# A change to a kernel

A Trainium2 kernel in Tile. Each change is traced through the code before it is run; then its result is given, and at the end why.

## The inputs

From the reference program:

~~~python
D_MODEL = 1024
BATCH = 1
SEQ = 2048
DEPTH = 1
CHUNK = 64
D_MLSTM = D_MODEL // 2
D_POOL = D_MODEL - D_MLSTM
N_HEADS = 4
HEAD_DIM = D_MLSTM // N_HEADS
CONV_WIDTH = 4
POOL_WINDOWS = (2, 4, 8, 16)
N_POOL_GROUPS = len(POOL_WINDOWS)
POOL_GROUP_DIM = D_POOL // N_POOL_GROUPS
N_EXPERT_GROUPS = 4
EXPERTS_PER_GROUP = 8
N_EXPERTS = N_EXPERT_GROUPS * EXPERTS_PER_GROUP
TOP_K = 2
D_EXPERT = D_MODEL // 2
MOE_BLOCK = 128
EPS = 1e-6
COL_U = 0
COL_V = COL_U + D_MLSTM
COL_O = COL_V + D_MLSTM
COL_I = COL_O + D_MLSTM
COL_F = COL_I + N_HEADS
COL_P = COL_F + N_HEADS
IN_COLS = COL_P + D_POOL
kernel_name = "hybrid_mlstm_pool_hmoe_block"
_drawn_inputs = setup_inputs
def setup_inputs(seed: int = 0) -> dict:
    key = jax.random.key(seed)
    ks = jax.random.split(key, 28)
    L = DEPTH
    def nrm(k, shape, scale):
        return jax.random.normal(k, shape, jnp.float32) * scale
    return {
        'x': nrm(ks[0], (BATCH, SEQ, D_MODEL), 1.0),
        'c': nrm(ks[1], (BATCH, D_MODEL), 1.0),
        'ada_w': nrm(ks[2], (L, D_MODEL, 6 * D_MODEL), D_MODEL ** -0.5),
        'ada_b': nrm(ks[3], (L, 6 * D_MODEL), 0.02),
        'norm1_g': 1.0 + nrm(ks[4], (L, D_MODEL), 0.02),
        'w_in': nrm(ks[5], (L, D_MODEL, IN_COLS), D_MODEL ** -0.5),
        'conv_w': nrm(ks[6], (L, CONV_WIDTH, D_MLSTM), CONV_WIDTH ** -0.5),
        'conv_b': nrm(ks[7], (L, D_MLSTM), 0.02),
        'w_q': nrm(ks[8], (L, N_HEADS, HEAD_DIM, HEAD_DIM), HEAD_DIM ** -0.5),
        'w_k': nrm(ks[9], (L, N_HEADS, HEAD_DIM, HEAD_DIM), HEAD_DIM ** -0.5),
        'b_igate': nrm(ks[10], (L, N_HEADS), 0.1),
        'b_fgate': jnp.linspace(3.0, 6.0, N_HEADS, dtype=jnp.float32)[None, :] + nrm(ks[11], (L, N_HEADS), 0.1),
        'mlstm_norm_g': 1.0 + nrm(ks[12], (L, D_MLSTM), 0.02),
        'mlstm_skip': 1.0 + nrm(ks[13], (L, D_MLSTM), 0.1),
        'w_pool': nrm(ks[14], (L, N_POOL_GROUPS, POOL_GROUP_DIM, POOL_GROUP_DIM), POOL_GROUP_DIM ** -0.5),
        'b_pool': nrm(ks[15], (L, D_POOL), 0.02),
        'pool_scale': 1.0 + nrm(ks[16], (L, D_POOL), 0.1),
        'w_out': nrm(ks[17], (L, D_MODEL, D_MODEL), D_MODEL ** -0.5),
        'norm2_g': 1.0 + nrm(ks[18], (L, D_MODEL), 0.02),
        'w_router_group': nrm(ks[19], (L, D_MODEL, N_EXPERT_GROUPS), D_MODEL ** -0.5),
        'b_router_group': nrm(ks[20], (L, N_EXPERT_GROUPS), 0.01),
        'w_router_expert': nrm(ks[21], (L, D_MODEL, N_EXPERTS), D_MODEL ** -0.5),
        'b_router_expert': nrm(ks[22], (L, N_EXPERTS), 0.01),
        'w_expert_gate': nrm(ks[23], (L, N_EXPERTS, D_MODEL, D_EXPERT), D_MODEL ** -0.5),
        'w_expert_up': nrm(ks[24], (L, N_EXPERTS, D_MODEL, D_EXPERT), D_MODEL ** -0.5),
        'w_expert_down': nrm(ks[25], (L, N_EXPERTS, D_EXPERT, D_MODEL), D_EXPERT ** -0.5),
        'final_g': 1.0 + nrm(ks[26], (D_MODEL,), 0.02),
    }
def setup_inputs(seed=0):
    import zlib
    import numpy as np
    out = dict(_drawn_inputs(seed))
    spreads = {}
    factors = {'b_igate': 200.0,
     'mlstm_norm_g': 3.791,
     'b_pool': 3.513,
     'b_router_group': 14.089,
     'b_router_expert': 15.047,
     'final_g': 21.64,
     'norm2_g': 2.682}
    for name, (base, spread) in spreads.items():
        noise = np.random.default_rng([zlib.crc32(name.encode()), seed]).standard_normal(out[name].shape)
        drawn = base * np.exp(spread * noise) if base else spread * noise
        out[name] = jnp.asarray(drawn.astype(out[name].dtype))
    for name, factor in factors.items():
        out[name] = (out[name] * factor).astype(out[name].dtype)
    return out
~~~

## The kernel

This version passes the check below. Parts that the changes do not touch are left out, as marked.

~~~python
from contextlib import ExitStack
import concourse.bass as bass
import concourse.tile as tile
from concourse import mybir
from concourse.bass import ds
from concourse._compat import with_exitstack
F32 = mybir.dt.float32
F32R = mybir.dt.float32r
BF16 = mybir.dt.bfloat16
I32 = mybir.dt.int32
AF = mybir.ActivationFunctionType
OP = mybir.AluOpType
# ... lines 13 to 15 left out
P = 128
T = 2048
D = 1024
# ... lines 19 to 22 left out
NE = 32
# ... lines 24 to 30 left out
CAP = T
# ... lines 32 to 35 left out
NB = 3
SF = 2
SR = P // 2
# ... lines 39 to 41 left out
def row_ap(ap, n, parts=P):
    return bass.AP(tensor=ap.tensor, offset=ap.offset, ap=[[0, parts], [1, n]])
@with_exitstack
def body(ctx, tc, x, c, ada_w, ada_b, norm1_g, w_in, conv_w, conv_b, w_q, w_k, b_igate, b_fgate,
         mlstm_norm_g, mlstm_skip, w_pool, b_pool, pool_scale, w_out, norm2_g, w_rg, b_rg, w_re, b_re,
         w_eg, w_eu, w_ed, final_g, out):
    nc = tc.nc
    V, S, G, PE, SP = nc.vector, nc.scalar, nc.gpsimd, nc.tensor, nc.sync
# ... lines 50 to 54 left out
    table = dram.tile([NE * CAP, 2], F32, name="table")
    const = ctx.enter_context(tc.tile_pool(name="const", bufs=1))
# ... lines 57 to 63 left out
    G.iota(base_e, pattern=[[CAP, NE]], base=0, channel_multiplier=0, allow_small_or_imprecise_dtypes=True)
    carry = const.tile([P, NE], F32, name="carry")
    V.memset(carry, 0.0)
    slots = const.tile([P, NB, 2, NE], F32, name="slots")
    gts = [slots[:, b, 1, :] for b in range(NB)]
    gix = [const.tile([P, NE], I32, name=f"gix{b}") for b in range(NB)]
    six = [const.tile([P, NE], I32, name=f"six{b}") for b in range(NB)]
    lim = const.tile([P, NE], F32, name="lim")
    pay_l = const.tile([P, 2, 2, 2], F32, name="pay_l")
    si_l = const.tile([P, 2, 2], I32, name="si_l")
    place = const.tile([NE, NB, NE], F32, name="place")
# ... lines 75 to 82 stand in the diff
            G.iota(place[:, b, at], pattern=[[step, n]], base=first_rank, channel_multiplier=0,
                   allow_small_or_imprecise_dtypes=True)
    def full_at(q):
        return rank_at[q] < N_FULL
    def half_at(q):
        return N_FULL <= rank_at[q] < N_FULL + N_HALF
    def open_at(q):
        return q != NE - 1 and (rank_at[q] < OPEN_HALF or N_FULL + N_HALF <= rank_at[q] < OPEN_NONE or q < SF)
    ecol = const.tile([P, 1], F32, name="ecol")
    G.iota(ecol, pattern=[[0, 1]], base=0, channel_multiplier=1, allow_small_or_imprecise_dtypes=True)
    def indices(b, cols, pin=lambda i: i):
        tok = slots[:, b, 0, cols]
        pin(V.tensor_scalar(gix[b][:, cols], tok, float(T - 1), None, op0=OP.min))
# ... lines 96 to 99 left out
    cnts = const.tile([P, NE], F32, name="cnts")
    last_scatter = []
    def rsqrt(pool, v, shape, name, pin=lambda i: i):
# ... lines 103 to 105 left out
        for _ in range(3):
# ... lines 107 to 114 left out
    with ExitStack() as actx:
# ... lines 116 to 132 left out
        first(SP.dma_start(cc, c.rearrange("b (p j) -> p (b j)", p=P)))
# ... lines 134 to 147 left out
        def ada_sum(six, a, slow=False):
            for j in range(KT):
                w = wk.tile([P, D], F32, name="adaw", tag="x1", bufs=NT)
                first(SP.dma_start(w, aw[:, j, six * D:(six + 1) * D]))
# ... lines 152 to 171 left out
        def ada_row(six, dst, g, slow=False):
            yield from ada_sum(six, dst, slow)
            for _ in range(6 if slow else 0):
                yield
            for hf in range(2):
                s = slice(hf * 512, hf * 512 + 512)
                b = wk.tile([P, 512], F32, name="adab", tag="xrh", bufs=3)
                SP.dma_start(b, row_ap(ada_b[0, six * D + hf * 512:six * D + hf * 512 + 512], 512))
# ... lines 180 to 182 left out
                if g is not None:
                    gr = wk.tile([P, 512], F32, name="adag", tag="z", bufs=1)
                    SP.dma_start(gr, row_ap(g[hf * 512:hf * 512 + 512], 512))
                    V.scalar_tensor_tensor(dst[:, s], dst[:, s], 1.0, gr, op0=OP.add, op1=OP.mult)
                yield
        def ada_rest():
# ... lines 189 to 192 left out
            SP.dma_start(modd[0:1, :], A2[0:1, :])
            yield from ada_row(3, B2, None, True)
            SP.dma_start(modd[1:2, :], B2[0:1, :])
            gate_f = wk.tile([P, D], F32, name="gate_f", tag="h2T", bufs=1)
            yield from ada_row(5, gate_f, None, True)
            SP.dma_start(gfd, gate_f[0:1, :])
            yield
        xqs = {}
        def load_x(ch):
            if ch >= NC:
                return
            for t in range(NT):
                xq = wk.tile([P, D], F32, name="xq", bufs=NT)
                r = (ch * NT + t) * P
                first(SP.dma_start(xq, x2[r:r + P, :]))
# ... lines 208 to 217 left out
        hhs = [hx.tile([P, KT // 2, CH], F32R, name="hh", tag="h", bufs=4) for _ in range(2)]
        hls = [hx.tile([P, KT // 2, CH], F32R, name="hl", tag="h", bufs=4) for _ in range(2)]
# ... lines 220 to 226 left out
        def unit_list(ch):
# ... lines 228 to 234 left out
            for _ in groups(ch):
# ... lines 236 to 240 left out
        def fetch(spec):
            kind, g, kh = spec
            ks = slice(kh * HK, (kh + 1) * HK)
            if kind == "w":
                raw = hx.tile([P, 2, 512], F32, name="wraw", tag=f"wraw{pos[0] % 2}")
                SP.dma_start(raw, w_out[0, kh * 2 * P:(kh + 1) * 2 * P, g * 512:g * 512 + 512]
                             .rearrange("(i p) n -> p i n", p=P))
            else:
# ... lines 249 to 251 left out
                first(SP.dma_start(raw[:, :, 0:256], wi[:, ks, c0:c0 + 256]))
                if w == 264:
                    G.tensor_copy(raw[:, :, 256:264], wif[:, ks, :])
            raw_q.append((raw, spec[0] == "w" and pos[0] >= len(specs) - 16 and pos[0] % 2 == 1))
        def prepare():
# ... lines 257 to 261 left out
            unit_q.append((hi, lo))
# ... lines 263 to 286 left out
        def in_v(ch, vh, ifc):
            w = 264 if vh == 0 else 256
            pb = [big([P, w]) for _ in range(NT)]
# ... lines 290 to 302 left out
        def in_w(evac):
            pb = [big([P, CH]) for _ in range(2)]
# ... lines 305 to 323 left out
        def out_w(ch, hf, tiles, ss, need_y):
            cs = slice(hf * 512, hf * 512 + 512)
            t0, nt = tiles[0], len(tiles)
            tk = slice(t0 * P, (t0 + nt) * P)
            pb = [big([P, 512]) for _ in tiles]
            for n, kk in enumerate((2, 3, 0, 1)):
# ... lines 330 to 333 left out
                for i in range(2):
# ... lines 335 to 339 left out
                    ys.append((yh, yl))
# ... lines 341 to 350 left out
            for t in tiles:
                r = (ch * NT + t) * P
                xr = wk.tile([P, 512], F32, name="xrh", bufs=3)
                SP.dma_start(xr, x2[r:r + P, cs])
# ... lines 355 to 359 left out
                if hf:
                    SP.dma_start(acc[r:r + P, :], x1)
# ... lines 362 to 364 left out
        def make_hT(ch):
# ... lines 366 to 388 left out
            for j in range(KT):
# ... lines 390 to 396 left out
                else:
                    hf = uc[:, j, :] if j < NH else pt[:, j - NH, HALO:HALO + CH]
                    first(S.activation(hf, p_, AF.Copy, scale=A1[:, j:j + 1]))
                    hfs.append(hf)
# ... lines 401 to 463 left out
        def mlstm(ch, res):
            late = None
            for t in range(NT):
# ... lines 467 to 530 left out
                late = mlstm_end(t, cols, nus, den, ssq)
# ... lines 532 to 646 left out
        def route(ch, lg, tiles):
# ... lines 648 to 706 left out
            def scatter():
                for t in range(nt):
                    for i in range(2):
                        st = G.indirect_dma_start(out=table[:, :], out_offset=bass.IndirectOffsetOnAxis(
                            ap=si[:, i, t:t + 1], axis=0), in_=pay[:, t, i, :], in_offset=None)
                        for q in scats:
                            tc.declare_no_dep(st.ins, q.ins, reason="each slot has one assignment")
                        scats.append(st)
                    yield
            yield
            if last:
                last_scatter.append(scatter())
            else:
                yield from scatter()
        def table_slots():
            tab = table.rearrange("(e b p) k -> b e (p k)", b=CAP // P, p=P)
            tb = wk.tile([NB * SF, 2 * P], F32, name="tb", tag="t2k", bufs=2)
            for b in range(NB):
                SP.dma_start(tb[b * SF:(b + 1) * SF, :], tab[b][0:SF])
            yield
            for _ in range(6):
                yield
            tp = sm([P, 2, NB * SF])
            for i in range(2):
                PE.transpose(tp[:, i, :], tb[:, i::2], ident[:NB * SF, :NB * SF])
            V.tensor_copy(slots[:, :, :, 0:SF], tp.rearrange("p v (b e) -> p b v e", b=NB))
            yield
        sums = []
        def to_slots(oh, rank, pay, nt, last):
            n = 2 * nt
            rk = rank.rearrange("p i t -> p (i t)")
            ov = wk.tile([P, 2, nt, 2, SF], F32, name="ov", tag="bcs", bufs=2)
            for i in range(2):
                V.scalar_tensor_tensor(ov[:, i, :, 0, :], bc(pay[:, :, i, 0:1], [P, nt, SF]), -2.0 * T,
                                       oh[:, i, :, 0:SF], op0=OP.add, op1=OP.mult)
                V.tensor_tensor(ov[:, i, :, 1, :], bc(pay[:, :, i, 1:2], [P, nt, SF]), oh[:, i, :, 0:SF], op=OP.mult)
            of = ov.rearrange("p i t v e -> p (i t) (v e)")
            po = sm([P, NB, 2, SF])
            for b in range(NB):
                rb = rk
                if b:
                    rb = small.tile([P, n], F32, name="rb", bufs=2)
                    V.tensor_scalar(rb, rk, -float(b * P), None, op0=OP.add)
# ... lines 750 to 754 left out
                if last:
                    V.tensor_tensor(slots[:, b, :, 0:SF], po[:, b], slots[:, b, :, 0:SF], op=OP.add)
                    indices(b, slice(0, SF))
            if not last:
                sums.append(po)
# ... lines 760 to 780 left out
        def dense(gen, every=1):
            n = 0
            for _ in gen:
# ... lines 784 to 790 left out
        for _ in range(KT):
            next(a1)
        for _ in range(3):
            next(b1)
        for _ in a1:
            pass
        for _ in range(KT):
            next(h0)
        for _ in range(KT - 3):
# ... lines 800 to 802 left out
        first(SP.dma_start(wif, wi[:, :, COL_I:COL_I + 8]))
# ... lines 804 to 806 left out
        for _ in b1:
            pass
        for _ in range(HK):
            next(h0)
        ahead(2)
        for _ in h0:
            pass
        wp_s = ca.tile([P, NH, DH], F32, name="wp_s")
        wqk = []
        for w in (w_q, w_k):
            t_ = wk.tile([P, NH, DH], F32, name="wqk", tag="t2k", bufs=2)
            first(S.dma_start(t_, w[0].rearrange("h d e -> d h e")))
            wqk.append(t_)
        first(S.dma_start(wp_s, w_pool[0].rearrange("h d e -> d h e")))
        wqk_t = []
        for w in wqk:
# ... lines 823 to 827 left out
            wqk_t.append(t_)
# ... lines 829 to 843 left out
        first(V.tensor_tensor(bps, bp, pscl, op=OP.mult))
# ... lines 845 to 852 left out
        first(S.dma_start(br[:, 0:4], row_ap(b_rg, 4)))
        first(S.dma_start(br[:, 4:36], row_ap(b_re, 32)))
# ... lines 855 to 859 left out
        G.affine_select(upper, upper, pattern=[[1, P]], compare_op=OP.is_gt, fill=0.0, base=0, channel_multiplier=-1)
# ... lines 861 to 872 left out
        for g, w in enumerate(WINDOWS):
            for t in range(w - 1):
                V.memset(wcor[:, g, t:t + 1], float(w) / (t + 1))
# ... lines 876 to 879 left out
        for q in range(NE * CAP // (P * P)):
            first(S.dma_start(tabf[q], fill))
        ss2 = None
        for ch in range(NC):
            if ch:
                load_x(ch + 1)
            if ch == 0:
                ada = ada_rest()
                side.append(ada)
            else:
                side.append(second(ch - 1, ss2, range(NT)))
                if ch == NC - 1:
                    side.append(table_slots())
# ... lines 893 to 927 left out
            def need_y():
                finish(ml)
                if not done:
                    for _ in y_mul():
                        pass
                    done.append(1)
            done = []
            for tiles in groups(ch):
# ... lines 936 to 939 left out
                if ch == NC - 1:
                    side.append(second(ch, ss2, tiles))
            finish(*side)
        V.tensor_copy(cnt_i, carry)
    lst = const.tile([1, 2 * NE + 1], I32, name="llist")
    def late_blocks(lp):
        nb = lp.tile([1, NE], F32, name="lnb")
        inc = lp.tile([1, NE], F32, name="linc")
        one = lp.tile([1, NE], F32, name="lone")
        jj = lp.tile([1, NE], F32, name="ljj")
        le = lp.tile([1, NE, NE], F32, name="lle")
# ... lines 951 to 957 stand in the diff
                if half_at(q) == half_at(r[0]) and full_at(q) == full_at(r[0]) and (len(r) == 1 or q - r[-1] == r[1] - r[0]):
                    r.append(q)
                    break
            else:
                runs.append([q])
        runs = [(r, slice(r[0], r[-1] + 1, r[1] - r[0] if len(r) > 1 else 1)) for r in runs]
        keep(V.memset(nb, 0.0))
        yield
        keep(V.memset(one, 1.0))
        yield
        for b in range(1, CAP // P):
            for r, at in runs if b < NB else [(None, slice(0, NE))]:
                if r and b == 1 and full_at(r[0]):
                    continue
                least = P + SR if r and b == 1 and half_at(r[0]) else b * P
                keep(V.scalar_tensor_tensor(nb[:, at], cnts[0:1, at], float(least), nb[:, at], op0=OP.is_gt, op1=OP.add))
# ... lines 974 to 979 stand in the diff
        yield
        keep(V.tensor_reduce(ej, le, axis=AX.X, op=OP.add))
        yield
        keep(V.tensor_scalar(ej, ej, float(NE - 1), None, op0=OP.min))
        yield
        keep(V.memset(one, float(NB)))
        yield
# ... lines 987 to 992 stand in the diff
        yield
        keep(V.tensor_scalar(bj, jj, one[:, 0:1], None, op0=OP.add))
        yield
        keep(V.tensor_tensor(le, le, bc(nb[:, None, :], [1, NE, NE]), op=OP.mult))
        yield
        keep(V.tensor_reduce(jj, le, axis=AX.X, op=OP.add))
        yield
        keep(V.tensor_tensor(bj, bj, jj, op=OP.subtract))
        yield
        keep(V.tensor_scalar(bj, bj, 0.0, float(CAP // P - 1), op0=OP.max, op1=OP.min))
        yield
        keep(V.tensor_copy(lst[:, 0:NE], ej))
# ... lines 1005 to 1007 left out
        keep(V.tensor_copy(lst[:, 2 * NE:2 * NE + 1], inc[:, NE - 1:NE]))
        yield
    with ExitStack() as mctx:
        cm = mctx.enter_context(tc.tile_pool(name="cm", reuse_waits="tile", bufs=1))
        wb = mctx.enter_context(tc.tile_pool(name="wb", reuse_waits="tile", bufs=2))
        ps = mctx.enter_context(tc.tile_pool(name="psm", reuse_waits="tile", bufs=2, space=PSUM))
        late = late_blocks(cm)
# ... lines 1015 to 1018 left out
        cnt_p = cm.tile([1, NE], I32, name="cnt_p")
        def load(e):
            if e >= NE:
                return
            if e < SF:
                eg, eu, ed = egw[e], euw[e], edw[e]
            else:
                q = nc.values_load(ids[0:1, e:e + 1], engines=(mybir.EngineType.SP,), min_val=0, max_val=NE - 1)
                eg, eu = (a[ds(q, 1)].rearrange("a p j n -> (a p) j n") for a in (egw, euw))
                ed = edw[ds(q, 1)].rearrange("a p s n -> (a p) s n")
            for m, src in enumerate((eg, eu)):
                for h in range(2):
                    raw = hx.tile([P, 4, 512], F32, name="eraw", tag="h", bufs=4)
                    loads.append(SP.dma_start(raw, src[:, h * 4:h * 4 + 4, :]))
                    raws[e, m, 2 * h], raws[e, m, 2 * h + 1] = raw[:, 0:2, :], raw[:, 2:4, :]
            for q in range(4):
                raw = hx.tile([P, 1, D], F32, name="eraw", tag="whi" if q < 2 else "wlo", bufs=2)
                loads.append(SP.dma_start(raw, ed[:, q:q + 1, :]))
                raws[e, 2, q] = raw
        keep = tc.keep_in_program_order
        on_pool = ((1, 1), (2, 1), (2, 3))
        def split_w(e, m, qs=range(4)):
# ... lines 1041 to 1043 left out
            for q in qs:
                bufs = 2 if m == 0 and q < 2 else 1
                hi = wb.tile([P, n, w], F32R, name="ehi", tag=f"ehi{m}{q}", bufs=bufs)
                lo = wb.tile([P, n, w], F32R, name="elo", tag=f"elo{m}{q}", bufs=bufs)
# ... lines 1048 to 1058 left out
        def gather_further(e):
            if e < NE and full_at(e):
                gather(e, 1)
            elif e < NE and half_at(e):
                gather(e, 1, SR)
        def x_t(e, b):
            xg = xgs[e, b]
            n = "" if b == 0 else "i"
            xh = wb.tile([P, KT, P], F32R, name="xh" + n, bufs=1)
            xl = wb.tile([P, KT, P], F32R, name="xl" + n, bufs=1)
            for q in range(2):
                p_ = ps.tile([P, 4, P], F32, name="pxt", tag="pxt", bufs=2)
                for j in range(4):
                    PE.transpose(p_[:, j, :], xg[:, q * 4 + j::KT], ident)
                s = slice(q * 4, q * 4 + 4)
                keep(S.activation(xh[:, s, :], p_, AF.Copy))
                keep(V.tensor_tensor(xl[:, s, :], p_, xh[:, s, :].bitcast(F32), op=OP.subtract))
            return xh, xl
# ... lines 1077 to 1080 left out
        class Block:
            def __init__(self, e, b, x):
                self.e, self.b, (self.xh, self.xl) = e, b, x
                self.pg = ps.tile([P, DE], F32, name="pg", bufs=1)
                self.a = wb.tile([P, DE], F32, name="act", bufs=1)
                self.ah = wb.tile([P, 4, P], F32R, name="ah", bufs=1)
                self.al = wb.tile([P, 4, P], F32R, name="al", bufs=1)
                self.pus, self.py, self.y = {}, {}, None
            def gate(self, k0=0, k1=KT):
                for k in range(k0, k1):
                    hi, lo = units[self.e, 0, k // 2]
                    mm3(self.pg, self.xh[:, k, :], self.xl[:, k, :], hi[:, k % 2, :], lo[:, k % 2, :], k == 0, k == KT - 1)
            def silu(self):
                keep(S.activation(self.a, self.pg, AF.Silu))
            def up(self, h, k0=0, k1=KT):
                if k0 == 0:
                    self.pus[h] = ps.tile([P, 256], F32, name="pu", bufs=2)
                cs = slice(h * 256, h * 256 + 256)
                for k in range(k0, k1):
                    hi, lo = units[self.e, 1, k // 2]
                    mm3(self.pus[h], self.xh[:, k, :], self.xl[:, k, :], hi[:, k % 2, cs], lo[:, k % 2, cs], k == 0,
                        k == KT - 1)
            def gated(self, h):
                cs = slice(h * 256, h * 256 + 256)
                keep(V.tensor_tensor(self.a[:, cs], self.a[:, cs], self.pus[h], op=OP.mult))
            def turn(self, h):
                p_ = ps.tile([P, 2, P], F32, name="pat", bufs=1)
                for j in range(2):
                    PE.transpose(p_[:, j, :], self.a[:, (2 * h + j) * P:(2 * h + j + 1) * P], ident)
                s = slice(2 * h, 2 * h + 2)
                keep(S.activation(self.ah[:, s, :], p_, AF.Copy))
                keep(V.tensor_tensor(self.al[:, s, :], p_, self.ah[:, s, :].bitcast(F32), op=OP.subtract))
            def down(self, k, hf):
                if hf not in self.py:
                    self.py[hf] = ps.tile([P, 512], F32, name=f"py{hf}", bufs=1)
                hi, lo = units[self.e, 2, k]
                cs = slice(hf * 512, hf * 512 + 512)
# ... lines 1118 to 1124 stand in the diff
            def add(self):
                keep(G.indirect_dma_start(out=acc[:, :], in_=self.y, in_offset=None, bounds_check=T - 1, oob_is_err=False,
                                          out_offset=bass.IndirectOffsetOnAxis(ap=six[self.b][:, self.e:self.e + 1], axis=0),
                                          compute_op=OP.add))
        class Half:
            def __init__(self, e, b, at, within):
                self.e, self.b, self.at, self.within = e, b, at, within
                self.xs = wb.tile([P, KT, P], F32R, name="xs", tag="xhi", bufs=1)
                self.y = wb.tile([SR, D], F32, name="ys", tag="xli", bufs=1)
                self.a = self.y[:, 512:1024]
                self.pus, self.py, self.as_ = {}, {}, None
            def turn_x(self, i):
                p_ = ps.tile([P, 4, SR], F32, name="pxs", tag="pxt", bufs=2)
                for j in range(4):
                    PE.transpose(p_[:, j, :], xgs[self.e, self.b][0:SR, i * 4 + j::KT], ident[0:SR, 0:SR])
                s = slice(i * 4, i * 4 + 4)
                keep(S.activation(self.xs[:, s, 0:SR], p_, AF.Copy))
                keep(V.tensor_tensor(self.xs[:, s, SR:P], p_, self.xs[:, s, 0:SR].bitcast(F32), op=OP.subtract))
# ... lines 1143 to 1145 left out
            def added(self, out_, p_):
                keep(S.activation(out_, p_[SR:P, :], AF.Copy))
                keep(V.tensor_tensor(out_, p_[0:SR, :], out_, op=OP.add))
# ... lines 1149 to 1153 left out
            def silu(self):
                for h in range(2):
                    cs = slice(h * 256, h * 256 + 256)
                    self.added(self.a[:, cs], self.pg[:, cs])
                for h in range(2):
                    cs = slice(h * 256, h * 256 + 256)
                    keep(S.activation(self.a[:, cs], self.a[:, cs], AF.Silu))
            def up(self, h, k0=0, k1=KT):
                if k0 == 0:
                    self.pus[h] = ps.tile([P, 256], F32, name="pu", bufs=2)
                cs = slice(h * 256, h * 256 + 256)
# ... lines 1165 to 1167 left out
            def gated(self, h):
                cs = slice(h * 256, h * 256 + 256)
# ... lines 1170 to 1172 left out
            def turn(self, h):
                if self.as_ is None:
                    self.as_ = wb.tile([P, 4, P], F32R, name="ahl", tag="ah", bufs=1) if self.within else \
                        hx.tile([P, 4, P], F32R, name="ahl", tag="wraw1")
                p_ = ps.tile([P, 2, SR], F32, name="pas", tag="pat", bufs=1)
                for j in range(2):
                    PE.transpose(p_[:, j, :], self.a[:, (2 * h + j) * P:(2 * h + j + 1) * P], ident[0:SR, 0:SR])
                s = slice(2 * h, 2 * h + 2)
                keep(S.activation(self.as_[:, s, 0:SR], p_, AF.Copy))
                keep(V.tensor_tensor(self.as_[:, s, SR:P], p_, self.as_[:, s, 0:SR].bitcast(F32), op=OP.subtract))
            def down(self, k, hf):
# ... lines 1184 to 1186 left out
                cs = slice(hf * 512, hf * 512 + 512)
                self.mm2(self.py[hf], self.as_[:, k, :], hi[:, 0, cs], lo[:, 0, cs], k == 0, k == 3)
            def weigh(self, hf):
                cs = slice(hf * 512, hf * 512 + 512)
                self.added(self.y[:, cs], self.py[hf])
                keep(V.scalar_tensor_tensor(self.y[:, cs], self.y[:, cs], gts[self.b][0:SR, self.e:self.e + 1],
                                            gate_f[0:SR, cs], op0=OP.mult, op1=OP.mult))
            def add(self):
                keep(G.indirect_dma_start(out=acc[:, :], in_=self.y, in_offset=None, bounds_check=T - 1, oob_is_err=False,
                                          out_offset=bass.IndirectOffsetOnAxis(ap=self.at[0:SR, self.e:self.e + 1], axis=0),
                                          compute_op=OP.add))
        def core(e, b, x, after=lambda m: None):
            A = Block(e, b, x)
            A.gate()
            A.silu()
            after("silu")
            A.up(0)
            A.gated(0)
            after("up0")
            A.up(1, 0, KT // 2)
            A.turn(0)
            A.up(1, KT // 2, KT)
            A.gated(1)
            after("up1")
            for hf in range(2):
                A.down(0, hf)
            A.turn(1)
            after("turn")
            for hf in range(2):
                A.down(1, hf)
            after("down")
            for k in (2, 3):
                for hf in range(2):
# ... lines 1220 to 1226 stand in the diff
            for i in range(2):
                H.turn_x(i)
            H.gate()
            H.silu()
            H.up(0)
            H.gated(0)
            H.up(1, 0, KT // 2)
            H.turn(0)
            H.up(1, KT // 2, KT)
            H.gated(1)
            H.down(0, 0)
            H.down(0, 1)
            H.down(1, 0)
            H.turn(1)
            H.down(1, 1)
            for hf in range(2):
# ... lines 1243 to 1249 stand in the diff
            A.gate(0, KT // 2)
            for i in range(2):
                H.turn_x(i)
            after("gate")
            A.gate(KT // 2, KT)
            A.silu()
            H.gate()
            after("silu")
            A.up(0)
            A.gated(0)
            H.silu()
            A.up(1, 0, KT // 2)
            A.turn(0)
            A.up(1, KT // 2, KT)
            A.gated(1)
            after("up0")
            H.up(0, 0, KT // 2)
            A.turn(1)
            H.up(0, KT // 2, KT)
            H.gated(0)
            H.up(1)
            H.gated(1)
            after("up1")
            for k in range(4):
                A.down(k, 0)
            H.turn(0)
            A.weigh(0)
            after("turn")
            for k in range(2):
                A.down(k, 1)
            H.turn(1)
            for k in (2, 3):
                A.down(k, 1)
            A.weigh(1)
            A.add()
            after("down")
            for hf in range(2):
                for k in range(4):
                    H.down(k, hf)
                H.weigh(hf)
            H.add()
        dyn = slice(SF, NE)
        of_order = {}
        def rank():
            t_ = wb.tile([NE, 4 + NB, NE], F32, name="key", tag="xli", bufs=1)
            key, eye, gt, col, pl = t_[:, 0, :], t_[:, 1, :], t_[:, 2, :], t_[:, 3, :], t_[:, 4:, :]
            cb = wb.tile([NE, P], F32, name="cntb", tag="xhi", bufs=1)
            one = ident[0:NE, 0:NE]
            keep(V.scalar_tensor_tensor(key, carry[0:NE, :], float(NE * T), base_e[0:NE, :], op0=OP.mult, op1=OP.subtract))
            keep(V.tensor_scalar(key[:, 0:SF], base_e[0:NE, 0:SF], -1.0, -float(NE * T), op0=OP.mult, op1=OP.add))
            keep(V.tensor_tensor(eye, key, one, op=OP.mult))
            keep(V.tensor_reduce(col[:, 0:1], eye, axis=AX.X, op=OP.add))
            keep(V.tensor_scalar(gt, key, col[:, 0:1], None, op0=OP.is_gt))
            keep(V.tensor_reduce(col[:, 1:2], gt, axis=AX.X, op=OP.add))
            keep(V.tensor_scalar(pl, place, col[:, 1:2], None, op0=OP.is_equal))
            keep(V.tensor_tensor(eye, carry[0:NE, :], one, op=OP.mult))
# ... lines 1306 to 1308 left out
        def ranked():
# ... lines 1310 to 1313 left out
            PE.matmul(p_[0:NB * NE, 1, 0:1], pl.rearrange("e b q -> e (b q)"), ecol[0:NE, :], start=True, stop=True)
            of_order["pat"] = p_
        def placed():
            p_ = of_order["pat"]
            keep(V.tensor_copy(ids, p_[0:1, 0, NE:2 * NE]))
            keep(V.tensor_copy(cnt_p, p_[0:1, 0, 0:NE]))
            keep(V.tensor_copy(cnts, p_[:, 0, 0:NE]))
            for b in range(NB):
                r = slice(b * NE, (b + 1) * NE)
                keep(V.tensor_scalar(trow[r, :], p_[r, 1, 0:1], float(CAP // P), float(b), op0=OP.mult, op1=OP.add))
        trow = cm.tile([NB * NE, 1], I32, name="trow")
        def fetch_slots():
            tb = hx.tile([NB * NE, 2 * P], F32, name="tb", tag="wraw0")
# ... lines 1327 to 1329 left out
        def turn_slots():
            tb = of_order["tb"]
            tp = ps.tile([P, 2, NB * NE], F32, name="ptb", tag="pat", bufs=1)
            for i in range(2):
                PE.transpose(tp[:, i, :], tb[:, i::2], ident[:NB * NE, :NB * NE])
            of_order["tp"] = tp
        def place_slots():
            tp = of_order["tp"].rearrange("p v (b e) -> p b v e", b=NB)
            keep(V.tensor_copy(slots[:, :, :, dyn], tp[:, :, :, dyn]))
            indices(0, dyn, keep)
        six_h = cm.tile([P, NE], I32, name="six_h")
        def place_further():
            for b in range(1, NB):
                indices(b, dyn, keep)
            keep(V.tensor_scalar(lim[:, dyn], cnts[:, dyn], float(P + SR), 2.0 * T, op0=OP.is_gt, op1=OP.mult))
            keep(V.tensor_tensor(six_h[:, dyn], lim[:, dyn], slots[:, 1, 0, dyn], op=OP.add))
        fg, rows_ = [], []
        def fetch_rows(t_):
            r = len(rows_) * P
            SP.dma_start(t_, acc[r:r + P, :])
            rows_.append(t_)
        def squares(xs):
            ss = cm.tile([P, len(xs)], F32, name="ssf", bufs=2)
            for i, x_ in enumerate(xs):
                jf = hx.tile([P, D], BF16, name="jf", tag="wraw0")
                keep(S.activation(jf, x_, AF.Square, accum_out=ss[:, i:i + 1]))
            return ss
        def roots(ss, n, name="rsf"):
            keep(V.tensor_scalar(ss, ss, 1.0 / D, EPS, op0=OP.mult, op1=OP.add))
            return rsqrt(cm, ss, [P, n], name, keep)
        def scaled(x_, rs, i, eng=V):
            if eng is not V:
                keep(S.activation(x_, x_, AF.Copy, scale=rs[:, i:i + 1]))
                keep(eng.tensor_tensor(x_, x_, fg[0], op=OP.mult))
                return
            keep(V.scalar_tensor_tensor(x_, x_, rs[:, i:i + 1], fg[0], op0=OP.mult, op1=OP.mult))
        def norm_squares(i):
            sums_of[i] = squares(rows_[i:i + 4])
        def norm_roots(i):
            roots_of[i] = roots(sums_of[i], 4, f"rsf{i // 4 % 2}")
        def norm_rows(*tiles, eng=V):
            for j in tiles:
                scaled(rows_[j], roots_of[j // 4 * 4], j % 4, eng)
# ... lines 1373 to 1393 stand in the diff
                for _ in range(4):
                    t_ = hx.tile([P, 2, D], F32, name="xf", tag="h", bufs=4)
                    for i in range(2):
                        fetch_rows(t_[:, i, :])
            elif (b, m) == (0, "up1"):
                for tag in ("whi", "wlo"):
# ... lines 1400 to 1405 stand in the diff
            elif (b, m) == (0, "end"):
                norm_roots(0)
                norm_rows(0, 1, 2, 3)
                norm_squares(4)
            elif (b, m) == (1, "silu"):
                norm_squares(8)
            elif (b, m) == (1, "up0"):
                norm_roots(4)
                norm_rows(4)
# ... lines 1415 to 1420 stand in the diff
                norm_roots(8)
                norm_rows(9, 11, eng=G)
                norm_rows(8, 10)
        load(0)
        gate_f = cm.tile([P, D], F32, name="gate_f")
        SP.dma_start(gate_f, bass.AP(tensor=gfd.tensor, offset=gfd.offset, ap=[[0, P], [1, D]]))
        gather(0, 0)
        split_w(0, 0, (0, 1))
        x0 = x_t(0, 0)
        gather(1, 0)
        for _ in last_scatter[0]:
            pass
        for e in range(NE):
            if e == 1:
                turn_slots()
                place_slots()
                gather(SF, 0)
            split_w(e, 0, (2, 3))
            if e < SF:
                gather(e, 1)
            elif not open_at(e):
# ... lines 1442 to 1446 left out
            def own(m, e=e):
                if m == "gate":
                    split_w(e, 1, (1, 0, 2, 3))
                elif m == "silu":
# ... lines 1451 to 1454 left out
                    split_w(e, 2, (3,))
            def following(m, e=e, nxt=nxt):
                if m == "up1":
                    split_w(e + 1, 0, (0,))
                elif m == "turn":
                    if e == 0:
                        placed()
                    if e + 1 < NE:
# ... lines 1463 to 1469 stand in the diff
                if e == 0:
# ... lines 1471 to 1476 stand in the diff
                own(m)
                following(m)
            def order_first(m):
                if m == "silu":
                    rank()
                elif m == "up1":
                    ranked()
                elif m == "down":
                    fetch_slots()
            if full_at(e):
                x1 = []
                def first_then(m, own=own, e=e, x1=x1):
# ... lines 1489 to 1495 stand in the diff
                last_y[:] = [core(e, 0, x0, first_then)]
                if e == NE - 1:
                    last_hook(0, "end")
                last_y.append(core(e, 1, x1[0], following))
            elif half_at(e):
                joint_core(e, x0, both)
            else:
                core(e, 0, x0, both)
            if open_at(e):
                with ExitStack() as after_loads:
                    after_loads.enter_context(tc.issue_after(loads[-1].ins))
                    lds, (cnt,) = nc.values_load_multi_w_load_instructions(
                        (cnt_i if e < SF else cnt_p)[0:1, e:e + 1], min_val=0, max_val=CAP, bass_reorder=False)
                for i in lds:
                    if i.ins.engine != mybir.EngineType.SP:
                        keep(i)
                def third(e=e):
                    if not full_at(e):
                        gather(e, 2)
                    with tc.If(cnt > 2 * P + SR) as more:
                        core(e, 2, x_t(e, 2))
                    with more.Else():
                        half_core(e, 2)
                def second_and_third(e=e):
                    core(e, 1, x_t(e, 1))
                    with tc.If(cnt > 2 * P):
                        third()
                if full_at(e):
                    with tc.If(cnt > 2 * P):
                        third()
                elif half_at(e):
                    with tc.If(cnt > P + SR):
                        gather(e, 1)
                        second_and_third()
                else:
                    with tc.If(cnt > P):
                        if e >= SF:
                            gather(e, 1)
                        with tc.If(cnt > P + SR) as more:
                            second_and_third()
                        with more.Else():
                            half_core(e, 1)
            if e >= SF and open_at(e):
                gather_further(e + 1)
            x0 = nxt[0] if nxt else None
# ... lines 1541 to 1553 stand in the diff
            pass
    n_late = nc.values_load(lst[0:1, 2 * NE:2 * NE + 1], min_val=0, max_val=NE)
    with tc.If(n_late > 0):
        with ExitStack() as lctx:
            lb = lctx.enter_context(tc.tile_pool(name="lb", bufs=1))
            lw = lctx.enter_context(tc.tile_pool(name="lw", bufs=2))
            ps = lctx.enter_context(tc.tile_pool(name="psl", bufs=1, space=PSUM))
            gate_l = lb.tile([P, D], F32, name="gate_l")
            SP.dma_start(gate_l, bass.AP(tensor=gfd.tensor, offset=gfd.offset, ap=[[0, P], [1, D]]))
# ... lines 1563 to 1565 left out
            tbl = table.rearrange("(e b p) k -> (e b) p k", b=CAP // P, p=P)
            with tc.For_i(0, n_late, 1) as j:
                qv = nc.values_load(lst[0:1, ds(j, 1)], engines=(mybir.EngineType.SP,), min_val=0, max_val=NE - 1)
                ev = nc.values_load(ids[0:1, ds(qv, 1)], engines=(mybir.EngineType.SP,), min_val=0, max_val=NE - 1)
                bv = nc.values_load(lst[0:1, ds(j + NE, 1)], engines=(mybir.EngineType.SP,), min_val=0,
                                    max_val=CAP // P - 1)
                sl = lb.tile([P, 2], F32, name="lsl")
                SP.dma_start(sl, tbl[ds(ev * (CAP // P) + bv, 1)].rearrange("a p k -> (a p) k"))
# ... lines 1574 to 1577 left out
                V.tensor_scalar(tf, sl[:, 0:1], float(T - 1), None, op0=OP.min)
# ... lines 1579 to 1582 left out
                xh = lb.tile([P, KT, P], F32R, name="lxh")
                xl = lb.tile([P, KT, P], F32R, name="lxl")
                for q in range(2):
# ... lines 1586 to 1588 left out
                    s = slice(q * 4, q * 4 + 4)
                    S.activation(xh[:, s, :], p_, AF.Copy)
                    V.tensor_tensor(xl[:, s, :], p_, xh[:, s, :].bitcast(F32), op=OP.subtract)
                def part(src, k, n):
                    raw = lw.tile([P, 1, 512], F32, name="lraw")
                    SP.dma_start(raw, src[ds(ev, 1), :, k * 512:(k + 1) * 512].rearrange("a p n -> p a n"))
# ... lines 1595 to 1599 left out
                for m, src in enumerate((wgr, wur)):
                    for k in range(KT):
                        hi, lo = part(src, k, 512)
                        PE.matmul(pgu[m], xh[:, k, :], hi, start=k == 0, stop=False)
                        PE.matmul(pgu[m], xh[:, k, :], lo, start=False, stop=False)
                        PE.matmul(pgu[m], xl[:, k, :], hi, start=False, stop=k == KT - 1)
# ... lines 1606 to 1616 left out
                for hf in range(2):
                    cs = slice(hf * 512, hf * 512 + 512)
# ... lines 1619 to 1628 left out
        with ExitStack() as fctx:
            fp = fctx.enter_context(tc.tile_pool(name="fp", reuse_waits="tile", bufs=3))
            fg = fp.tile([P, D], F32, name="fg", bufs=1)
            S.dma_start(fg, row_ap(final_g, D))
            for t0 in range(0, T // P, 2):
                n = 2
                xt_ = fp.tile([P, n, D], F32, name="xf", bufs=4)
                SP.dma_start(xt_, acc[t0 * P:(t0 + n) * P, :].rearrange("(a p) d -> p a d", p=P))
# ... lines 1637 to 1642 left out
                for i in range(n):
                    V.scalar_tensor_tensor(xt_[:, i, :], xt_[:, i, :], rs[:, i:i + 1], fg, op0=OP.mult, op1=OP.mult)
                S.dma_start(o2[t0 * P:(t0 + n) * P, :].rearrange("(a p) d -> p a d", p=P), xt_)
_INS = ['x', 'c', 'ada_w', 'ada_b', 'norm1_g', 'w_in', 'conv_w', 'conv_b', 'w_q', 'w_k', 'b_igate', 'b_fgate',
        'mlstm_norm_g', 'mlstm_skip', 'w_pool', 'b_pool', 'pool_scale', 'w_out', 'norm2_g', 'w_router_group',
        'b_router_group', 'w_router_expert', 'b_router_expert', 'w_expert_gate', 'w_expert_up', 'w_expert_down',
        'final_g']
_OUTS = [((1, 2048, 1024), 'float32')]
def kernel(**inputs):
# ... lines 1652 to 1658 left out
    for name in _INS:
        a = _np.ascontiguousarray(inputs[name])
        arrays[f"in_{name}_dram"] = a
        args.append(nc.dram_tensor(f"in_{name}_dram", a.shape, _mybir.dt.from_np(a.dtype), kind="ExternalInput").ap())
    for i, (shape, dtype) in enumerate(_OUTS):
        dt = _mybir.dt.from_np(_np.dtype(dtype))
        args.append(nc.dram_tensor(f"out_{i}_dram", shape, dt, kind="ExternalOutput").ap())
# ... lines 1666 to 1669 left out
~~~

## The check

Each version is built for the chip and then run in the instruction-level simulator with its race detector on. The run must end, and the outputs must be finite and agree with the reference within bounds. A version can fail by a data race, a semaphore race, a deadlock, NaN or inf, wrong values, a read of memory that it has not written, or a refusal by the build. The simulator fills memory that was never written with NaN and refuses most reads of bytes that still belong to an earlier tile. Tile gives a tile its slot at its first write; tiles of one tag take their slots in the order in which the code first writes them, while other ready work may be reordered; a deadlock over slots is found when the kernel is built.

## Change 1, to the kernel above

~~~diff
--- before.py
+++ after.py
@@ -75,8 +75,7 @@
     n_dyn = NE - SF
     rank_at = [n_dyn + i for i in range(SF)] + [0] * n_dyn
     for at, n, first_rank, step in ((slice(0, SF), SF, n_dyn, 1), (slice(SF, NE, 2), n_dyn // 2, n_dyn // 2, 1),
-                                    (slice(SF + 1, SF + 14, 4), 4, 0, 1), (slice(SF + 17, NE - 1, 4), 3, 5, 1),
-                                    (slice(NE - 1, NE), 1, 4, 1),
+                                    (slice(SF + 1, NE - 1, 4), (n_dyn + 2) // 4 - 1, 1, 1), (slice(NE - 1, NE), 1, 0, 1),
                                     (slice(SF + 3, NE, 4), n_dyn // 4, n_dyn // 2 - 1, -1)):
         rank_at[at] = [first_rank + step * i for i in range(n)]
         for b in range(NB):
@@ -951,7 +950,7 @@
         ej = lp.tile([1, NE], F32, name="lej")
         bj = lp.tile([1, NE], F32, name="lbj")
         keep = tc.keep_in_program_order
-        shut = [q for q in range(NE) if not open_at(q)]
+        shut = [q for q in range(NE - 1) if not open_at(q)]
         runs = []
         for q in shut:
             for r in runs:
@@ -974,6 +973,14 @@
                 yield
         keep(V.tensor_tensor_scan(inc, one, nb, 0.0, op0=OP.mult, op1=OP.add))
         yield
+        end, before = slice(NE - 1, NE), slice(NE - 2, NE - 1)
+        keep(V.tensor_scalar(ej[:, 0:1], inc[:, end], 0.0, None, op0=OP.is_gt))
+        yield
+        for b in range(NB):
+            keep(V.scalar_tensor_tensor(nb[:, end], cnts[0:1, end], float(b * P), nb[:, end], op0=OP.is_gt, op1=OP.add))
+            yield
+        keep(V.scalar_tensor_tensor(inc[:, end], nb[:, end], ej[:, 0:1], inc[:, before], op0=OP.mult, op1=OP.add))
+        yield
         keep(V.tensor_scalar(jj, base_e[0:1, :], 1.0 / CAP, None, op0=OP.mult))
         yield
         keep(V.tensor_tensor(le, bc(inc[:, None, :], [1, NE, NE]), bc(jj[:, :, None], [1, NE, NE]), op=OP.is_le))
@@ -987,6 +994,8 @@
         for r, at in runs:
             keep(V.memset(one[:, at], 2.0 if full_at(r[0]) else 1.0))
             yield
+        keep(V.memset(one[:, end], 0.0))
+        yield
         keep(V.tensor_tensor(nb, nb, one, op=OP.add))
         yield
         keep(V.tensor_tensor(nb[:, 0:NE - 1], nb[:, 0:NE - 1], one[:, 1:NE], op=OP.subtract))
@@ -1118,7 +1127,7 @@
                 mm3(self.py[hf], self.ah[:, k, :], self.al[:, k, :], hi[:, 0, cs], lo[:, 0, cs], k == 0, k == 3)
             def weigh(self, hf):
                 if self.y is None:
-                    self.y = wb.tile([P, D], F32, name="y", tag="xhi" if self.e == NE - 1 and self.b else "y", bufs=1)
+                    self.y = wb.tile([P, D], F32, name="y", bufs=1)
                 cs = slice(hf * 512, hf * 512 + 512)
                 keep(V.scalar_tensor_tensor(self.y[:, cs], self.py[hf], gts[self.b][:, self.e:self.e + 1], gate_f[:, cs],
                                             op0=OP.mult, op1=OP.mult))
@@ -1220,7 +1229,8 @@
                     A.down(k, hf)
             for hf in range(2):
                 A.weigh(hf)
-            A.add()
+            if e < NE - 1:
+                A.add()
             return A.y
         def half_core(e, b):
             H = Half(e, b, six[b], True)
@@ -1243,7 +1253,9 @@
                 for k in (2, 3):
                     H.down(k, hf)
                 H.weigh(hf)
-            H.add()
+            if e < NE - 1:
+                H.add()
+            return H.y
         def joint_core(e, x, after):
             A = Block(e, 0, x)
             H = Half(e, 1, six_h, False)
@@ -1373,21 +1385,22 @@
                 SP.dma_start(o2[j * P:(j + 1) * P, :], rows_[j])
         sums_of, roots_of = {}, {}
         again, last_y = {}, []
+        def room_again(b):
+            tag, n = (("xh", 1), ("xl", 1), ("ehi00", 2))[b]
+            again[b] = wb.tile([P, D], F32, name="xa", tag=tag, bufs=n)
         def fetch_again(b):
             q = NE - 1
-            x_ = again[b] = wb.tile([P, D], F32, name="xa", tag=("xh", "xl")[b], bufs=1)
+            x_ = again[b]
             keep(G.indirect_dma_start(out=x_, out_offset=None, in_=acc[:, :], bounds_check=T - 1, oob_is_err=False,
                                       in_offset=bass.IndirectOffsetOnAxis(ap=gix[b][:, q:q + 1], axis=0)))
+        def add_again(b):
+            keep(V.tensor_tensor(again[b], again[b], last_y[b], op=OP.add))
         def store_again(b):
             q = NE - 1
             return keep(G.indirect_dma_start(out=o2, out_offset=bass.IndirectOffsetOnAxis(ap=six[b][:, q:q + 1], axis=0),
                                              in_=again[b], in_offset=None, bounds_check=T - 1, oob_is_err=False))
         def last_hook(b, m):
             if (b, m) == (0, "silu"):
-                for _ in late:
-                    pass
-                fg.append(cm.tile([P, D], F32, name="fg", tag="lle"))
-                SP.dma_start(fg[0], row_ap(final_g, D))
                 for q in range(2):
                     for part in ("ehi", "elo"):
                         fetch_rows(wb.tile([P, D], F32, name="xf", tag=f"{part}0{q}", bufs=2))
@@ -1400,6 +1413,7 @@
                     for _ in range(2):
                         fetch_rows(hx.tile([P, D], F32, name="xf", tag=tag, bufs=2))
                 for i in range(2):
+                    room_again(i)
                     fetch_again(i)
             elif (b, m) == (0, "down"):
                 norm_squares(0)
@@ -1415,6 +1429,7 @@
             elif (b, m) == (1, "up1"):
                 norm_rows(5)
             elif (b, m) == (1, "turn"):
+                add_again(0)
                 norm_rows(6, 7)
                 norm_squares(12)
             elif (b, m) == (1, "down"):
@@ -1463,7 +1478,7 @@
                         nxt.append(x_t(e + 1, 0))
                     if e + 2 != SF:
                         gather(e + 2, 0)
-                    if e:
+                    for _ in range(2 if e else 0):
                         next(late, None)
                 elif m == "down":
                     split_w(e + 1, 0, (1,))
@@ -1471,6 +1486,11 @@
                     order_first(m)
                 elif e == 1 and m == "up0":
                     place_further()
+                if e == NE - 4 and m == "silu":
+                    for _ in late:
+                        pass
+                    fg.append(cm.tile([P, D], F32, name="fg", tag="lle"))
+                    SP.dma_start(fg[0], row_ap(final_g, D))
                 if e == NE - 1:
                     last_hook(1, m)
             def both(m, own=own, following=following):
@@ -1489,7 +1509,7 @@
                     own(m)
                     if m == "turn":
                         x1.append(x_t(e, 1))
-                    if m == "down" and open_at(e):
+                    if m == "down":
                         gather(e, 2)
                     if e == NE - 1:
                         last_hook(0, m)
@@ -1541,13 +1561,28 @@
         norm_roots(12)
         norm_rows(13, 15, eng=G)
         norm_rows(12)
-        for i in range(2):
-            keep(V.tensor_tensor(again[i], again[i], last_y[i], op=OP.add))
+        norm_rows(14)
+        add_again(1)
         ss = squares([again[i] for i in range(2)])
-        norm_rows(14)
         rs = roots(ss, 2, "rsa")
         for i in range(2):
             scaled(again[i], rs, i)
+        room_again(2)
+        lds, (cnt,) = nc.values_load_multi_w_load_instructions(cnt_p[0:1, NE - 1:NE], min_val=0, max_val=CAP,
+                                                               bass_reorder=False)
+        for i in lds:
+            if i.ins.engine != mybir.EngineType.SP:
+                keep(i)
+        with tc.If(cnt > 2 * P):
+            fetch_again(2)
+            with tc.If(cnt > 2 * P + SR) as more:
+                y = core(NE - 1, 2, x_t(NE - 1, 2))
+                keep(V.tensor_tensor(again[2], again[2], y, op=OP.add))
+            with more.Else():
+                y = half_core(NE - 1, 2)
+                keep(V.tensor_tensor(again[2][0:SR], again[2][0:SR], y, op=OP.add))
+            scaled(again[2], roots(squares([again[2]]), 1, "rsc"), 0)
+            store_again(2)
         stored = [store_again(b) for b in range(2)]
         tc.declare_no_dep(stored[1].ins, stored[0].ins, reason="an expert has a token once")
         for _ in late:
~~~

### Trace

1. The hunks in order.
- `rank_at` slices: positions 3..27 by 4 and position 31 get new ranks; touches `rank_at`, `place`.
- `shut`: drops position 31.
- After the scan: writes `ej[:,0:1]`, `nb[end]`, `inc[end]`.
- `one[end]` memset to 0.
- `weigh`: `y` always has tag `y`.
- `core` and `half_core`: no add to `acc` for position 31; `half_core` returns `H.y`.
- `room_again`, `fetch_again`, `add_again`: tags `xh`, `xl`, `ehi00`.
- `last_hook`: `late` and `fg` leave it; `room_again` and `add_again(0)` enter.
- `following`: two `late` steps per expert; draining and `fg` at position 28.
- `gather(e, 2)` for every full expert.
- Tail: a third block for position 31 under `tc.If`, storing to `o2`.

2. Ranks. `n_dyn` is 30. `slice(3, 31, 4)` is 3,7,11,15,19,23,27, seven places; `(30+2)//4-1` is 7, ranks 1..7. Position 31 has rank 0. `slice(5, 32, 4)` is 5..29, seven places, ranks 14 down to 8. Even places 2..30 have ranks 15..29. Ranks 0..29 each occur once, 30 and 31 stand on positions 0 and 1, and every iota writes as many columns as its slice has.

3. Is the late list right once `acc` lacks position 31's sum? The late pass rebuilds every output row from `acc`, so it must then process all blocks of position 31. With 31 out of `shut`, the counting loop touches `nb[31]` only for b >= 3. `inc` is then scanned; `ej[0]` is 1 when any late block exists, position 31's included. The new loop adds `cnts > 0`, `> 128`, `> 256`, giving `nb[31]` the full block count. `inc[31] = nb[31]*ej[0] + inc[30]`. With flag 0, `inc[30]` is 0 as well, so `n_late` is 0. With flag 1, all blocks are counted once.

4. Is the starting block 0 for position 31? After the edits, `nb[q] + one[q] - one[q+1]` summed over the finished prefix telescopes. `bj = j + one[0] - sum`, so at position 31 it is `j - inc[30] + one[31]`, and `one[31]` is 0: blocks 0, 1, 2 and on. Another shut full position still begins at 2, a half one at 1, others at 3 or 1. `ej[0]` is scratch, since `tensor_reduce(ej, le, ...)` rewrites all of `ej` after the flag has been read. The list bound also holds. 4096 assignments hold at most 32 whole blocks' worth of tokens, and partial late blocks sit behind whole blocks that are not late, save in position 31, which is the largest expert.

5. When is `late` first stepped, and is `cnts` there? `placed()` runs at e = 0 "turn" and writes `cnts`; steps happen only for nonzero e. Draining stands in `following` at e = 28, "silu". Position 28 has rank 28, so it is not expected to be full; `both` calls `following` under either `core` or `joint_core`, and each has a "silu" call. `fg` reuses tag `lle`, 4096 bytes per partition on both sides, and its first write comes after the generator has issued its last read of `le`. Its first reader is `norm_rows(0, ...)` at (0, "end") of expert 31. No reader precedes it.

6. The shared `y` slot. Block 0 of expert 31 returns `y`; block 1 now wants the one slot of that tag. Does block 1 wait on a reader issued later? In `core`, `after("turn")` precedes `A.weigh`. There `last_hook(1, "turn")` runs `add_again(0)`, the only reader of the first `y`. It is on VectorE in kept order, before the `weigh` that rewrites the slot. `add_again(0)` waits for `fetch_again(0)`, issued at (0, "up1"), after `A.up(1, ...)`, the last reader of `xh`. `last_y[0]` is set when the first `core` returns. The cycle does not form. The second `y` is read by `add_again(1)`, before the tail's `core` writes a third.

7. The tail's buffers. `room_again(2)` asks for `ehi00`, two slots, the count `split_w` gives for m = 0, q = 0. One holds expert 31's gate weights, which the tail's `A.gate()` still reads. Could `xa` have to wait for that slot and stall forever, its own write being in front of the gate? The other slot holds the row tile fetched at (0, "silu"), row 0. `norm_rows(0, ...)` scales and stores it long before the tail, so that slot is released by earlier work and allocation draws from free slots. Up and down weights of expert 31 have had no later tile under their tags in the printed lines: rows use `ehi00`, `elo00`, `ehi01`, `elo01`, `h`, `whi`, `wlo`. `elo00` and the 01 tags also have two slots, of which one is the weights.

8. Other tiles there: `x_t(31, 2)` takes `xhi` and `xli`, free after block 1 now that its `y` no longer sits in `xhi`. The half path takes `xhi` for `xs` and `xli` for `y`, in the other arm. `xgs[31, 2]` is written by `gather(e, 2)` at "down" of block 0, reached because the `open_at` guard is gone; `x_t(e, 0)` and `x_t(e, 1)` have by then consumed the first two gathers. The lines of `gather` are left out, so its tag is not visible.

9. Indices and values in the third block. `place_further` fills `gix`, `six` for b = 1, 2 over `dyn`, which includes 31; `slots` has all three. `gix` is clamped to T-1, so empty slots still read a real row and `xa` is finite in all 128 rows. Between 257 and 320 tokens, the half arm adds 64 rows; slots 64..127 are empty and the scatter skips them by `bounds_check`. `y` is [64, 1024] against `again[2][0:SR]`: shapes agree, both operands in SBUF from partition 0. With 256 or fewer, nothing under the tail's `tc.If` is written or read.

10. Does `acc` at these fetches hold all other experts, and does `o2` end right? Every other add outside the late pass is issued on GpSimd in kept order before expert 31's fetches, with the tile's dependency on `acc`. Expert 31 no longer writes `acc`, so the later `fetch_again(2)` sees the same sums. The 16 row stores to `o2` precede `store_again(2)` in code; the three scatters then name different tokens, since an expert holds a token once. `declare_no_dep` concerns only the two outer stores, whose rows are disjoint.

11. The count: `cnt_p[0:1, 31:32]` was written by `placed()`. The loads lack `issue_after`, which affects only when SP reads a value that has long been fixed. Loads on other engines are kept in order, as before the other conditionals. The new [P, 1] temporaries of `rsc` are a few bytes; the space total cannot be formed.

12. Weighing. No fault has followed from the printed lines. The riskiest new access is the write of `again[2]` into `ehi00` while expert 31's gate weights remain live. It is closed by the two slots and by `norm_rows(0, 1, 2, 3)` having released the row tile. Remaining doubt is the hidden `gather` tag and slot handling of a tile first written inside the conditional. The forecast is that the version passes.

Verdict before the run: it passes the check (chance of passing: 77 in 100).

### Result

The version passed the check.

## Why change 1 passed

A near version deadlocked:

~~~text
DeadlockException: Deadlock detected!
Tile y_22265 (needed by I-22266, InstTensorScalarPtr from kernel.py::1132) is waiting for a slot of tag 'y' (without tag= or offset=, a tile's tag is its name) of pool 'wb' (bufs=1); all of that tag's slots are held by y_22053.
If the tiles on a line above must be live at the same time, raise bufs= for their tag or give some of them another tag.
  line 1699, in kernel: with _tile.TileContext(nc) as tc:
~~~

From that version to this one:

~~~diff
--- before.py
+++ after.py
@@ -1394,4 +1394,6 @@
             keep(G.indirect_dma_start(out=x_, out_offset=None, in_=acc[:, :], bounds_check=T - 1, oob_is_err=False,
                                       in_offset=bass.IndirectOffsetOnAxis(ap=gix[b][:, q:q + 1], axis=0)))
+        def add_again(b):
+            keep(V.tensor_tensor(again[b], again[b], last_y[b], op=OP.add))
         def store_again(b):
             q = NE - 1
@@ -1428,4 +1430,5 @@
                 norm_rows(5)
             elif (b, m) == (1, "turn"):
+                add_again(0)
                 norm_rows(6, 7)
                 norm_squares(12)
@@ -1560,6 +1563,5 @@
         norm_rows(12)
         norm_rows(14)
-        for i in range(2):
-            keep(V.tensor_tensor(again[i], again[i], last_y[i], op=OP.add))
+        add_again(1)
         ss = squares([again[i] for i in range(2)])
         rs = roots(ss, 2, "rsa")
~~~

Once `weigh` gives every block's `y` the tag `y` with `bufs=1`, the two blocks of position 31 share one slot. The first `y` has no `A.add()` among its readers, since `core` now skips that call at position 31; its only reader is the addition into `again[0]`. That reader must therefore be written before block 1's `A.weigh` first writes its own `y`. Here it is: `last_hook(1, "turn")` calls `add_again(0)`, and in `core` `after("turn")` stands before `A.weigh(hf)`. The block 0 `y` is in `last_y` by then, because the first `core` has returned, and `again[0]` was filled by `fetch_again(0)` issued at (0, "up1").

The near version kept both additions in the tail, after `norm_rows(14)`, in the loop `for i in range(2)`. Both stand behind block 1's `weigh` on VectorE under `keep`. So `y_22265` waited for the slot of tag `y` in pool `wb`, held by `y_22053`, whose reader came later: the message names this tag, its `bufs=1` and the holder. The message gives no expert, but line 1132 is the write in `weigh`, and the lines that differ move only position 31's additions, so the two are its first and second blocks. The rule comes from the message and from the code's order.

On a chip. No chip run of this version is shown, and a pass in the simulator leaves that open.

The trace in hindsight. The forecast was right, and step 6 decided it: it asks whether block 1's `y` waits on a later reader and closes with `add_again(0)` before `A.weigh`, the very lines the near version lacks. Step 12 ranks the `ehi00` write as riskiest; the run of the near version shows the `y` slot as the place that broke. Step 7's "Up and down weights of expert 31 have had no later tile under their tags in the printed lines" and step 8's untold `gather` tag rest on left-out lines, as does step 5's "it is not expected to be full", which turns on the unprinted `N_FULL`. Step 1 is wrong that all of positions 3..27 by 4 get new ranks: 19, 23 and 27 keep ranks 5, 6 and 7. Step 4's "the largest expert" holds only among the ranked experts, since `key[:, 0:SF]` puts experts 0 and 1 last whatever their counts; the list bound holds without it. The pass settles for the checker that the slots of the tail's tiles are obtained; how `ehi00` is freed is inferred, and whether the body of the tail's `cnt > 2 * P` ran is not shown.

To carry over. When a change puts two tiles under one tag with `bufs=1` and moves the reader that frees the first, check that this reader is written before the first write of the second, on an engine whose instructions are kept in program order.
